# A change to a kernel

A Trainium2 kernel in raw Bass. Each change is traced through the code before it is run; then its result is given, and at the end why.

## The inputs

From the reference program:

~~~python
D_MODEL = 1024
BATCH = 1
SEQ = 256
DEPTH = 2
GRID_W = 64
CTX_LEN = 256
N_MIXERS = 2
N_HEADS = 16
HEAD_DIM = D_MODEL // N_HEADS
NA_KH = 8
NA_KW = 16
NA_QCB = NA_KW
NA_KCB = 2 * NA_KW
WA_KV_HEADS = 4
WA_GROUPS = N_HEADS // WA_KV_HEADS
WA_WINDOW = 128
WA_BLOCK = 128
D_FF = 2816
FFN_RES = 0.5
ROPE_BASE = 10000.0
N_MOD = 9
ALPHA = (2 * DEPTH) ** 0.25
BETA = (8 * DEPTH) ** -0.25
LN_EPS = 1e-5
NEG_INF = -1e30
N_NA_LAYERS = (DEPTH + 1) // 2
N_WA_LAYERS = DEPTH // 2
EPS = 1e-6
FFN_DIM = 1408
Q_BLOCK = 128
SB_HEADS = 4
SB_HEAD_DIM = 64
SB_WIDTH = SB_HEADS * SB_HEAD_DIM
ML_HEADS = 4
ML_HEAD_DIM = 128
ML_WIDTH = ML_HEADS * ML_HEAD_DIM
ML_CHUNK = 128
ML_CONV = 4
ML_FORGET_BIAS_LO = 3.0
ML_FORGET_BIAS_HI = 6.0
MLA_HEADS = 4
MLA_NOPE = 64
MLA_ROPE = 32
MLA_QK = MLA_NOPE + MLA_ROPE
MLA_V = 64
MLA_WIDTH = MLA_HEADS * MLA_V
MLA_Q_RANK = 256
MLA_KV_RANK = 128
ROPE_THETA = 10000.0
N_BRANCH = 3
N_IN = sum(w for _, w in SEGMENTS)
_drawn_inputs = setup_inputs
def setup_inputs(seed=0):
    out = dict(first_inputs(seed))
    for name, value in second_inputs(seed + 1).items():
        if name != "x":
            out[name + "_2"] = value
    return out
def setup_inputs(seed=0):
    import zlib
    import numpy as np
    out = dict(_drawn_inputs(seed))
    spreads = {}
    factors = {'b_mod': 4.81,
     'na_rpb': 8.0,
     'wa_sinks': 8.0,
     'ffn1_norm_2': 4.368,
     'mix_norm_2': 3.165,
     'ml_conv_b_2': 50.69,
     'ml_out_norm_2': 7.252,
     'mla_q_norm_2': 8.0,
     'mla_kv_norm_2': 8.0,
     'mla_q_gain_2': 8.0,
     'mla_k_gain_2': 8.0,
     'ffn2_norm_2': 5.486}
    for name, (base, spread) in spreads.items():
        noise = np.random.default_rng([zlib.crc32(name.encode()), seed]).standard_normal(out[name].shape)
        drawn = base * np.exp(spread * noise) if base else spread * noise
        out[name] = __import__('jax').numpy.asarray(drawn.astype(out[name].dtype))
    for name, factor in factors.items():
        out[name] = (out[name] * factor).astype(out[name].dtype)
    return out
~~~

## The kernel

This version passes the check below. Parts that the changes do not touch are left out, as marked.

~~~python
from contextlib import ExitStack
import numpy as np
import concourse.bass as bass
from concourse import mybir
P = 128
D = 1024
KC = D // P
S = 256
T2 = 2 * S
FF = 2816
HALF = FF // 2
FC = HALF // P
FF2 = 1408
NH = 16
HD = 64
GRID_W = 64
# ... lines 17 to 22 left out
START_CHUNKS = 2 * KC
ALPHA = 4 ** 0.25
ML_H, SB_H, MLA_H = 4, 4, 4
QK = 96
# ... lines 27 to 36 left out
        self.sem, self.name, self.book, self.n = sem, name, book, 0
    def up(self, label=None):
        self.n += 1
        if label is not None:
            self.book[(self.name, label)] = self.n
        return self.sem, 1
    def here(self):
        return self.sem, self.n
    def at(self, *label):
        label = label[0] if len(label) == 1 else label
        if (self.name, label) not in self.book:
            self.book.setdefault("missing", set()).add((self.name, label))
        return self.sem, self.book.get((self.name, label), 1)
def columns(*widths):
    at, out = 0, {}
# ... lines 52 to 62 left out
VEC2, N_VEC2 = columns(("ffn1_norm", KC), ("mix_norm", KC), ("ffn2_norm", KC), ("b_sbq", 2), ("b_sbk", 2),
# ... lines 64 to 72 left out
        at, n = cols[name]
# ... lines 74 to 123 left out
    phases = {}
# ... lines 125 to 147 left out
    for ph in phases.values():
        ph.u0 = u
        u += ph.n
    return phases
def build(nc, A, book):
    phases = plan()
    unit_size = [ph.size for ph in phases.values() for _ in range(ph.n)]
    n_units = len(unit_size)
    ctx, block1, start_mem, ffn1_mem, att_mem, block2, ffn2_mem, mix_mem, merge_mem = (ExitStack() for _ in range(9))
    def sb(name, shape, dt=F32, scope=ctx):
        return scope.enter_context(nc.sbuf_tensor(name, shape, dt))
    def sem(name):
        return ctx.enter_context(nc.semaphore(name))
    def tally(name):
        return Tally(sem(name), name, book)
    banks = ctx.enter_context(nc.psum_tensor("banks", [P, 8, 512], F32))
# ... lines 164 to 167 left out
    squares = sb("squares", [P, 2, T2])
    sums = sb("sums", [P, 2, T2])
    scaled = sb("scaled", [P, 2, T2])
    full_u = sb("full_u", [P, 2, T2])
    rstd = sb("rstd", [P, T2])
# ... lines 173 to 178 stand in the diff
    mod_slot = sb("mod_slot", [P, 2, D], scope=block1)
    sinks = sb("sinks", [P, NH], scope=block1)
    vS1 = sb("vS1", [P, 7, KC, 2], scope=block1)
    vS0 = sb("vS0", [P, 7, KC, 2], scope=block1)
    vG = sb("vG", [P, 6, KC, 2], scope=block1)
# ... lines 184 to 194 left out
    vv = sb("vv", [P, 4, D], scope=att_mem)
    att_mem.close()
    block1.close()
    u2hi = sb("u2hi", [P, KC, S], F32R, scope=block2)
    u2lo = sb("u2lo", [P, KC, S], F32R, scope=block2)
# ... lines 200 to 206 stand in the diff
    rope_s = sb("rope_s", [QK, S], scope=block2)
    f2hi = sb("f2hi", [P, FC, S], F32R, scope=ffn2_mem)
    f2lo = sb("f2lo", [P, FC, S], F32R, scope=ffn2_mem)
    silu_a2 = sb("silu_a2", [P, 2, S], scope=ffn2_mem)
    hidden2 = sb("hidden2", [P, 2, S], scope=ffn2_mem)
# ... lines 212 to 242 left out
        at, n = cols[name]
        return table[:, at:at + n]
    def vec2(l, name, k=0, n=1):
        at = VEC2[name][0] + k
        return v2[:, l, at:at + n]
    ident = c("ident")
    landed = [sem("weights_landed_0"), sem("weights_landed_1")]
    hi_done = sem("weights_hi_done")
    lo_done = sem("weights_lo_done")
    product = sem("product_done")
    evicted = sem("product_evicted")
    mod_landed = [sem("modulation_weights_landed_0"), sem("modulation_weights_landed_1")]
    start_landed = [sem(f"start_modulation_weights_landed_{i}") for i in range(START_CHUNKS // 2)]
    mod_done = sem("modulation_products_done")
    window_loaded = sem("window_tables_loaded")
    crow_loaded = sem("modulation_inputs_loaded")
    inputs_loaded = sem("inputs_loaded")
    block2_loaded = sem("block2_inputs_loaded")
    mla_loaded = sem("mla_weights_loaded")
    bias_loaded = [sem("na_bias_loaded_0"), sem("na_bias_loaded_1")]
# ... lines 263 to 269 stand in the diff
        if u >= 2:
            sp.wait_ge(lo_done, plus(u - 1, 2, it))
        sp.dma_start(raw[u % 2][:, 0:ph.size], A[ph.array][ph.index + i]).then_inc(landed[u % 2], 16)
    def sweep_loads(sp, ph):
        sweep(sp, ph, lambda u, i, it: load(sp, ph, i, u, it))
    after_norm = [ph for name, ph in phases.items() if name.endswith((".in0", ".q", ".z"))]
    split_early = {ph.u0 + 1 for ph in after_norm}
    def split_hi(act, u, it=None, early=False):
        if u >= n_units or (it is None and u in split_early and not early):
            return
        act.wait_ge(landed[u % 2], plus(16 * (u // 2 + 1), 16, it))
        if u >= 2:
            act.wait_ge(product, plus(2 * (u - 1), 4, it))
        act.copy(whi[u % 2][:, 0:unit_size[u]], raw[u % 2][:, 0:unit_size[u]]).then_inc(hi_done, 1)
    def split_lo(dve, u, it=None, early=False):
        if u >= n_units or (it is None and u in split_early and not early):
            return
        n = unit_size[u]
        dve.wait_ge(hi_done, plus(u + 1, 2, it))
        dve.tensor_tensor(wlo[u % 2][:, 0:n], raw[u % 2][:, 0:n], whi[u % 2][:, 0:n].bitcast(F32),
                          ALU.subtract).then_inc(lo_done, 1)
    def sweep(e, ph, one):
        first = min(2, ph.n)
        for i in range(first):
            one(ph.u0 + i, i, None)
        pairs = (ph.n - first - 1) // 2 if ph.n >= 8 else 0
        if pairs:
            with e.Fori(0, pairs) as it:
                for j in range(2):
                    one(ph.u0 + first + j, 2 * it + (first + j), it)
        for i in range(first + 2 * pairs, ph.n):
            one(ph.u0 + i, i, None)
    def start_unit(pe, u, it=None, per=2):
        pe.wait_ge(lo_done, plus(u + 1, per, it))
        if u >= 2:
            pe.wait_ge(evicted, plus(u - 1, per, it))
    def bank(u, half):
        return 2 * (u % 2) + half
    def cols(t, u, k, a, b):
        return t[u % 2][:, k * 256 + a:k * 256 + b]
    def feature_major(pe, u, half, chunks, x_hi, x_lo, T, out=None, arrived=None):
# ... lines 311 to 319 left out
    def first_unit(pe, ph, s, x_hi, x_lo, T):
        u = ph.u0
        start_unit(pe, u)
        for k in range(KC):
            pe.wait_ge(*DVE_.at("u", s, k))
            for v in (u,):
                for half in range(2):
# ... lines 327 to 331 left out
                    if k == KC - 1:
                        mm.then_inc(product, 1)
# ... lines 334 to 342 left out
    def mod_load(pool, n, it=None):
        if n >= START_CHUNKS + 2:
            pool.wait_ge(mod_done, plus(2 * (n - 1), 4, it))
        pool.dma_start(mod_slot[:, n % 2], A["w_mod"][plus(n, 2, it)]).then_inc(mod_landed[n % 2], 16)
# ... lines 347 to 356 left out
    def mod_products(dve, n, it=None, source=None, ready=None):
        source = mod_slot[:, n % 2] if source is None else source
        ready = (mod_landed[n % 2], plus(16 * ((n - START_CHUNKS) // 2 + 1), 32, it)) if ready is None else ready
        dve.wait_ge(*ready)
        flat_mods = mods[:].rearrange("p l m v -> p (l m v)")
        junk = squares[:].rearrange("p a b -> p (a b)")
        for v in range(2):
            if n or v:
                dve.wait_ge(mod_done, plus(2 * n + v, 8, it))
# ... lines 366 to 368 left out
    def start_load(pool, n):
# ... lines 370 to 372 left out
        pool.dma_start(mod_start[:, n % half], A["w_mod"][n]).then_inc(start_landed[n % half], 16)
    def mod_start_dve(dve):
# ... lines 375 to 378 left out
        dve.wait_ge(inputs_loaded, 16 * N_INPUTS)
# ... lines 380 to 385 left out
    def vectors_dve(dve, chunks, *parts):
# ... lines 387 to 389 left out
        at = VEC1["b_mod"][0]
        bias = v1[:, at + first:at + last].rearrange("p (m o) -> p m o", o=1)
        dve.wait_ge(mod_done, 2 * last)
        for v in range(2):
            dve.tensor_tensor(mv[:, :, v:v + 1], mv[:, :, v:v + 1], bias, ALU.add).then_inc(*DVE_.up())
        dve.wait_ge(*DVE_.here())
        for what, s in zip(parts[0::2], parts[1::2]):
            l, j = s // 3, s % 3
            for v in range(2):
# ... lines 399 to 404 left out
                shift, scale, gated_by = (mods[:, l, (3 * j + m) * KC:(3 * j + m + 1) * KC, v] for m in range(3))
# ... lines 406 to 409 left out
                dve.tensor_scalar(s1, scale, 1.0, None, ALU.add).then_inc(*DVE_.up())
# ... lines 411 to 416 left out
                dve.tensor_tensor(s0, s0, shift, ALU.add).then_inc(*DVE_.up())
# ... lines 418 to 428 left out
    def start_act(act):
        act.wait_ge(crow_loaded, 16)
        act.activation(crow[:], crow[:], ACT.Silu).then_inc(*ACT_.up("c silu"))
        split_hi(act, 0)
        split_hi(act, 1, early=True)
    def kinds(T):
        return ((0, 0, S), (1, S, T2)) if T == T2 else ((0, 0, S),)
    def squares_act(act, s, T, source, ccs):
        for cc in ccs:
            act.wait_ge(*source(cc))
            if cc >= 2:
                act.wait_ge(*POOL_.at("sq sum", s, cc - 2))
            act.activation(squares[:, cc % 2, 0:T], h[:, cc, 0:T], ACT.Square).then_inc(*ACT_.up(("sq", s, cc)))
    def sums_pool(pool, s, T, source, mean):
        for cc in range(KC - 2):
# ... lines 444 to 454 left out
            else:
                pool.wait_ge(*POOL_.at("sq sum", s, cc - 1))
                pool.tensor_tensor(sums[:, 1, 0:T], sums[:, 1, 0:T], squares[:, cc % 2, 0:T], ALU.add)\
                    .then_inc(*POOL_.up(("sq sum", s, cc)))
    def means_pe(pe, s, T, source):
        def means(bank_, parts):
            for n, (ready, x) in enumerate(parts):
                pe.wait_ge(*ready)
                mm = pe.matmul(banks[:, bank_, 0:T], c("mean1024"), x, start=(n == 0), stop=(n == len(parts) - 1))
            return mm
        last = (KC - 2, KC - 1)
        if source is not None:
            means(4, [(POOL_.at("sum", s, KC - 3), sums[:, 0, 0:T])] + [(source(cc), h[:, cc, 0:T]) for cc in last])
        means(5, [(POOL_.at("sq sum", s, KC - 3), sums[:, 1, 0:T])]
# ... lines 469 to 475 stand in the diff
        if mean:
            act.activation(var[:, 0:T], banks[:, 4, 0:T], ACT.Square).then_inc(*ACT_.up(("mean2", s)))
            act.wait_ge(*DVE_.at("var", s))
            act.activation(var[:, 0:T], var[:, 0:T], ACT.Ln, bias=c("ln_eps")).then_inc(*ACT_.up())
        else:
            act.activation(var[:, 0:T], banks[:, 5, 0:T], ACT.Ln, bias=c("rms_eps")).then_inc(*ACT_.up())
        act.wait_ge(*ACT_.here())
        act.activation(rstd[:, 0:T], var[:, 0:T], ACT.Exp, scale=-0.5).then_inc(*ACT_.up(("rstd", s)))
    def centre_dve(dve, s, T):
        dve.wait_ge(*ACT_.at("mean2", s))
        dve.tensor_tensor(var[:, 0:T], banks[:, 5, 0:T], var[:, 0:T], ALU.subtract).then_inc(*DVE_.up())
        dve.wait_ge(*DVE_.here())
        dve.tensor_scalar(var[:, 0:T], var[:, 0:T], 0.0, None, ALU.max).then_inc(*DVE_.up(("var", s)))
        for cc in range(KC // 2):
            centre_chunk(dve, s, T, cc)
    def centre_chunk(dve, s, T, cc):
        dve.tensor_tensor(h[:, cc, 0:T], h[:, cc, 0:T], banks[:, 4, 0:T], ALU.subtract)\
            .then_inc(*DVE_.up(("centred", s, cc)))
    def layer_input_act(act, s, T, ready, scale, shift, x_hi, src=None):
        for cc in range(KC):
            if ready is not None:
                act.wait_ge(*ready(cc))
            x = h[:, cc] if src is None else src(cc)
            for kind, a, b in kinds(T):
                args = dict(scale=scale(cc, kind)) | ({} if shift is None else dict(bias=shift(cc, kind)))
                act.activation(x_hi[:, cc, a:b], x[:, a:b], ACT.Identity, **args)\
                    .then_inc(*ACT_.up(("u hi", s, cc)))
# ... lines 503 to 506 left out
            act.activation(full_u[:, cc % 2, 0:S], x[:, 0:S], ACT.Identity, scale=scale(cc, 0),
                           bias=shift(cc, 0)).then_inc(*ACT_.up(("full", s, cc)))
    def full_ctx_pool(pool, s):
        for cc in range(KC):
# ... lines 511 to 513 left out
            pool.tensor_scalar(full_u[:, cc % 2, S:T2], h[:, cc, S:T2], vS1[:, s, cc, 1:2], vS0[:, s, cc, 1:2],
                               ALU.mult, ALU.add).then_inc(*POOL_.up(("full", s, cc)))
    def low_dve(dve, s, T, cc, x_hi, x_lo):
        dve.wait_ge(*ACT_.at("full", s, cc))
        if T == T2:
            dve.wait_ge(*POOL_.at("full", s, cc))
        dve.tensor_tensor(x_lo[:, cc, 0:T], full_u[:, cc % 2, 0:T], x_hi[:, cc, 0:T].bitcast(F32),
                          ALU.subtract).then_inc(*DVE_.up(("u", s, cc)))
    def normed(cc):
        return (scaled, full_u)[cc // 2 % 2][:, cc % 2]
    def low2_dve(dve, s, l, name, cc, x_hi, x_lo):
        dve.wait_ge(*ACT_.at("u hi", s, cc))
# ... lines 526 to 528 left out
    def residual_pool(pool, s, T):
        if s < 5:
            full_ctx_pool(pool, s)
            pool.wait_ge(*POOL_.at("full", s, KC - 1))
        for cc in range(KC):
            pool.wait_ge(*ACT_.at("full", s, cc))
# ... lines 535 to 537 left out
            else:
                pool.tensor_scalar(h[:, cc, 0:T], h[:, cc, 0:T], gA[:, s - 1, cc:cc + 1],
                                   bA[:, s - 1, cc:cc + 1], ALU.mult, ALU.add).then_inc(*POOL_.up(("h", s, cc)))
    def last_evicted(ph):
        return lambda cc: (evicted, ph.u0 + cc // 2 + 1)
# ... lines 543 to 546 left out
    def norm1_dve(dve, s, T):
        if s in TAKES:
            split_lo(dve, TAKES[s].u0 + 1, early=True)
        centre_dve(dve, s, T)
        dve.wait_ge(*ACT_.at("rstd", s))
        for cc in range(KC + 1):
            if cc < KC:
                dve.wait_ge(*DVE_.at("centred", s, cc))
                dve.tensor_tensor(h[:, cc, 0:T], h[:, cc, 0:T], rstd[:, 0:T], ALU.mult)\
                    .then_inc(*DVE_.up(("n", s, cc)))
            if cc < KC // 2:
                centre_chunk(dve, s, T, cc + KC // 2)
            if cc and s < 6:
                low_dve(dve, s, T, cc - 1, uhi, ulo)
    def norm1_act(act, s, T):
        rstd_act(act, s, T, True)
        if s < 6:
            layer_input_act(act, s, T, lambda cc: DVE_.at("n", s, cc), scale1(s), shift1(s), uhi)
            return
        for cc in range(KC):
# ... lines 567 to 572 stand in the diff
        for cc in range(KC + 1):
            if cc < KC:
                if cc >= 4:
                    dve.wait_ge(*DVE_.at("u", s, cc - 4))
                dve.tensor_tensor(normed(cc)[:, 0:S], h[:, cc, 0:S], rstd[:, 0:S], ALU.mult)\
                    .then_inc(*DVE_.up(("n", s, cc)))
            if cc:
                low2_dve(dve, s, l, name, cc - 1, x_hi, x_lo)
    def norm2_act(act, s, l, name, x_hi):
        rstd_act(act, s, S, False)
        layer_input_act(act, s, S, lambda cc: DVE_.at("n", s, cc), lambda cc, kind: vec2(l, name, cc), None,
                        x_hi, src=normed)
    seen, at = {}, 0
    for name, ph in phases.items():
        if ".in" in name:
            seen[name] = at
# ... lines 589 to 599 stand in the diff
                feature_major(pe, u, half, range(KC), x_hi, x_lo, T).then_inc(product, 1)
        sweep(pe, ph, one)
    def ffn_in_act(act, name, T, buf):
        ph = phases[name]
        def one(u, i, it):
            f = seen[name] + u - ph.u0
            split_hi(act, u + 1, it)
            act.wait_ge(product, plus(2 * u + 1, 4, it))
            if u >= 2:
                act.wait_ge(evicted, plus(u - 1, 2, it))
            act.activation(buf["a"][:, u % 2, 0:T], banks[:, bank(u, 0), 0:T], ACT.Silu).then_inc(f_silu, 1)
            act.wait_ge(evicted, plus(u + 1, 2, it))
            act.copy(buf["hi"][:, i, 0:T], buf["full"][:, u % 2, 0:T]).then_inc(f_hi, 1)
        sweep(act, ph, one)
    def ffn_in_dve(dve, name, T, buf):
        ph = phases[name]
        def one(u, i, it):
            f = seen[name] + u - ph.u0
            split_lo(dve, u + 1, it)
            dve.wait_ge(product, plus(2 * u + 2, 4, it))
            dve.wait_ge(f_silu, plus(f + 1, 2, it))
            if f >= 2:
                dve.wait_ge(f_split, plus(f - 1, 2, it))
            dve.tensor_tensor(buf["full"][:, u % 2, 0:T], buf["a"][:, u % 2, 0:T], banks[:, bank(u, 1), 0:T],
                              ALU.mult).then_inc(evicted, 1)
            dve.wait_ge(f_hi, plus(f + 1, 2, it))
            dve.tensor_tensor(buf["lo"][:, i, 0:T], buf["full"][:, u % 2, 0:T],
                              buf["hi"][:, i, 0:T].bitcast(F32), ALU.subtract).then_inc(f_split, 1)
            if it is not None and name in MOD_FIRST:
                for n in range(2):
                    mod_products(dve, MOD_FIRST[name] + 2 * ((u - ph.u0) % 2) + n, it)
        sweep(dve, ph, one)
        vectors_after(dve, name)
    def ffn_out_pe(pe, name, T, buf):
        ph, before = phases[name], seen[name.replace("out", "in")]
        for i in range(ph.n):
            start_unit(pe, ph.u0 + i)
            for half in range(2):
                feature_major(pe, ph.u0 + i, half, range(FC), buf["hi"], buf["lo"], T,
                              arrived=(lambda k: (f_split, before + k + 1)) if i + half == 0 else None)\
                    .then_inc(product, 1)
    def out_pe(pe, name, T, x_hi, x_lo, arrived):
        ph = phases[name]
        for i in range(ph.n):
            start_unit(pe, ph.u0 + i)
            for half in range(2):
                feature_major(pe, ph.u0 + i, half, range(KC), x_hi, x_lo, T,
                              arrived=arrived if i + half == 0 else None).then_inc(product, 1)
    def out_act(act, name, s=None, T=None):
# ... lines 649 to 661 stand in the diff
                if ready is not None:
                    dve.wait_ge(*ready(cc))
                for kind, a, b in kinds(T):
                    ins = dve.scalar_tensor_tensor(h[:, cc, a:b], banks[:, bank(u, half), a:b], gated_by(cc, kind),
                                                   h[:, cc, a:b], ALU.mult, ALU.add)
            ins.then_inc(evicted, 1)
# ... lines 668 to 673 stand in the diff
        after = dict(s=s + 1, T=T)
        if engine == "pe":
            for half in range(2):
                ffn_in_pe(e, f"{tag}.in{half}", s, T, uhi, ulo)
                ffn_out_pe(e, f"{tag}.out{half}", T, WIDE)
            means_pe(e, s + 1, T, last_evicted(phases[f"{tag}.out1"]))
        if engine == "act":
            for half in range(2):
                ffn_in_act(e, f"{tag}.in{half}", T, WIDE)
                out_act(e, f"{tag}.out{half}", **(after if half else {}))
        if engine == "dve":
            for half in range(2):
                ffn_in_dve(e, f"{tag}.in{half}", T, WIDE)
                out_dve(e, f"{tag}.out{half}", T, gate1(s),
                        last_evicted(phases[f"{tag}.out0"]) if half else lambda cc: POOL_.at("h", s, cc))
# ... lines 689 to 731 left out
    def attention_act(act, tag, tiles, y_hi):
        N = len(tiles)
        for n in range(N + 3):
            if n < N:
# ... lines 736 to 739 left out
                act.activation(probs(n)[:, 0:t["n"]], banks[:, score_bank(n), 0:t["n"]], ACT.Exp,
                               bias=small[:, n % 4:n % 4 + 1], accum_out=small[:, 4 + n % 4:5 + n % 4])\
# ... lines 742 to 745 left out
            if 1 <= n <= N:
# ... lines 747 to 751 left out
                act.copy(probs_t[:, m % 2, 0:w], banks[:, 2 + m % 2, 0:w]).then_inc(*ACT_.up((tag, "probs_t", m)))
# ... lines 753 to 778 left out
                        dve.scalar_tensor_tensor(part, part, t["scale"], t["added"], ALU.mult, ALU.add)\
# ... lines 780 to 820 left out
                tiles[-1]["added ready"] = POOL_.at("bias", hd) if t == 0 else None
# ... lines 822 to 850 left out
        for what, T in (("q", Tq), ("k", T2)):
# ... lines 852 to 860 left out
        ph = phases[f"{tag}.v"]
# ... lines 862 to 870 left out
        for what, T, dst, scale in (("q", Tq, qT, HD ** -0.5), ("k", T2, kT, 1.0)):
# ... lines 872 to 879 left out
        ph = phases[f"{tag}.v"]
# ... lines 881 to 899 left out
        ph = phases[f"{tag}.v"]
        e.wait_ge(evicted, ph.u0 + ph.n)
    def wa_rope_pe(pe):
        for j in range(10):
            src = qT[:, j, 0:S] if j < KC else kT[:, j - KC, 0:S]
# ... lines 905 to 920 left out
    def bias_pool(pool):
        pool.wait_ge(mod_done, 2 * (MOD_FIRST["L0.v"] + KC))
        for hd in range(NH + 1):
# ... lines 924 to 927 left out
            if hd >= 1:
                m = hd - 1
                pool.wait_ge(bias_loaded[m % 2], 16 * (m // 2 + 1))
                bias = na_bias[:, m % 2, :].rearrange("p (r c) -> p r c", c=GRID_W)
# ... lines 932 to 935 left out
        ph = phases[f"M{l}.z"]
# ... lines 937 to 952 left out
    def z_act(act, l):
        ph = phases[f"M{l}.z"]
        for i in range(ph.n):
# ... lines 956 to 961 left out
            for half in range(2):
# ... lines 963 to 979 left out
                else:
                    ins = act.activation(kr[HD:QK, :], banks[HD:QK, bank(u, 1), 0:S], ACT.Identity,
                                         bias=vec2(l, "b_kr")[HD:QK])
# ... lines 983 to 987 left out
        for cc in range(KC):
# ... lines 989 to 999 left out
    def z_dve(dve, l):
        ph = phases[f"M{l}.z"]
        for i in range(ph.n):
# ... lines 1003 to 1006 left out
            if i in (2, 7, 8):
                for tile in range(2):
                    dst = sbv[:, tile, :] if i == 2 else mlv[:, tile, (i - 7) * 256:(i - 6) * 256]
# ... lines 1010 to 1023 left out
        ph = phases[f"M{l}.z"]
# ... lines 1025 to 1110 left out
    LF, CUM, FTOT, R_, M_, RMAX, NEGM, EXPARG, EXPS, DEN, RDEN, SS, MNEW, ABS = 0, 1, 2, 3, 4, 5, 6, 7, 9, 11, 13, 14, 15, 16
# ... lines 1112 to 1164 left out
    def ml_act(act, l):
# ... lines 1166 to 1170 left out
        act.activation(ab, ab, ACT.Exp, scale=-1.0).then_inc(*ACT_.up())
        act.wait_ge(*ACT_.here())
        act.activation(ab, ab, ACT.Ln, bias=c("one")).then_inc(*ACT_.up(("ml ln", l)))
# ... lines 1174 to 1184 left out
        for hd in range(4):
            act.activation(full_u[:, 0, hd * P:(hd + 1) * P], banks[:, 0, hd * P:(hd + 1) * P], ACT.Copy,
                           scale=slot(EXPS)[:, hd:hd + 1]).then_inc(*ACT_.up(("ml k end", l)))
# ... lines 1188 to 1195 left out
        act.activation(slot(SS), slot(SS), ACT.Ln, scale=1 / 128, bias=c("rms_eps")).then_inc(*ACT_.up())
        act.wait_ge(*ACT_.here())
        act.activation(slot(SS), slot(SS), ACT.Exp, scale=-0.5).then_inc(*ACT_.up(("ml rms", l)))
# ... lines 1199 to 1202 left out
        tt, up = dve.tensor_tensor, DVE_.up
# ... lines 1204 to 1342 left out
        act.activation(rot, ms, ACT.Ln, bias=c("rms_eps")[0:QK]).then_inc(*ACT_.up())
        act.wait_ge(*ACT_.here())
        act.activation(rot, rot, ACT.Exp, scale=-0.5).then_inc(*ACT_.up(("mla head rms", l)))
        attention_act(act, f"M{l}", mla_tiles(), yhi)
    def mla_dve(dve, l):
        up = DVE_.up
        dve.wait_ge(*ACT_.at("mla rms", l))
        for k in range(3):
            gain = vec2(l, "q_norm", k) if k < 2 else vec2(l, "kv_norm")
# ... lines 1352 to 1370 left out
        ph = phases[f"M{l}.ffn0.out0"]
# ... lines 1372 to 1378 left out
    def rope_tables_dve(dve):
        ang, turns, red = sums[0:QK, 0, 0:S], sums[0:QK, 1, 0:S], (squares[0:QK, 0, 0:S], squares[0:QK, 1, 0:S])
        up, TURN, MAGIC = DVE_.up, 2 * np.pi, float(1.5 * 2 ** 23)
# ... lines 1382 to 1405 left out
        for l in range(2):
            b = vec2(l, "b_sbq", 0, 2)
            dve.tensor_scalar(b, b, HD ** -0.5, None, ALU.mult).then_inc(*up("sbq bias"))
# ... lines 1409 to 1413 left out
        ph = phases[f"M{l}.merge"]
# ... lines 1415 to 1417 left out
    def merge_pe(pe, l):
# ... lines 1419 to 1421 left out
        for g in range(2):
            pe.wait_ge(*DVE_.at(f"M{l}", "out", g))
        def one(u, j, it):
            start_unit(pe, u, it, per=4)
            for half in range(2):
                if j < 3:
                    feature_major(pe, u, half, range(KC), u2hi, u2lo, S).then_inc(product, 1)
                    continue
                b = bank(u, half)
                feature_major(pe, u, half, range(0, 2), yhi, ylo, S, out=banks[:, b, 0:S])
                feature_major(pe, u, half, range(2, 6), yhi, ylo, S, out=banks[:, b, S:2 * S])
                feature_major(pe, u, half, range(6, 8), yhi, ylo, S, out=banks[:, 4 + half, 0:S])\
                    .then_inc(product, 1)
        merge_loop(pe, l, one)
    def split_hi_merge(act, u, it):
        act.wait_ge(landed[u % 2], 16 * (u // 2 + 1) + 32 * it)
        act.wait_ge(product, 2 * (u - 1) + 8 * it)
        act.copy(whi[u % 2][:, 0:KC * 256], raw[u % 2][:, 0:KC * 256]).then_inc(hi_done, 1)
    def merge_act(act, l):
        def one(u, j, it):
            split_hi_merge(act, u + 1, it)
            if j == 3:
                for half in range(2):
                    act.wait_ge(merged_full, 16 * l + 2 * half + 2 + 4 * it)
                    ins = act.copy(mhi[:, 2 * it + half, :], gated[:, half, 0, :])
                    ins.then_inc(merged_hi, 1)
                return
            if j == 0:
                act.wait_ge(evicted, u + 4 * it)
            for half in range(2):
                act.wait_ge(product, 2 * u + half + 1 + 8 * it)
                at = VEC2["b_gates"][0] + 8 * j + half
                ins = act.activation(gate[:, 2 * j + half, :], banks[:, bank(u, half), 0:S], ACT.Sigmoid,
                                     bias=v2[:, l, bass.ds(at + 2 * it, 1)])
            ins.then_inc(evicted, 1)
        merge_loop(act, l, one)
    merged_hi = sem("merged_hi_done")
    merged_lo = sem("merged_lo_done")
    merged_full = sem("merged_full_done")
    gated_done = sem("branches_gated")
    def merge_dve(dve, l):
        def one(u, j, it):
            dve.wait_ge(hi_done, u + 2 + 4 * it)
            v = (u + 1) % 2
            dve.tensor_tensor(wlo[v][:, 0:KC * 256], raw[v][:, 0:KC * 256], whi[v][:, 0:KC * 256].bitcast(F32),
                              ALU.subtract).then_inc(lo_done, 1)
            if j < 3:
                return
            dve.wait_ge(evicted, u + 4 * it)
            for half in range(2):
                dve.wait_ge(product, 2 * u + half + 1 + 8 * it)
                for b in range(3):
                    src = banks[:, bank(u, half), b * S:(b + 1) * S] if b < 2 else banks[:, 4 + half, 0:S]
                    ins = dve.tensor_tensor(gated[:, half, b, :], gate[:, 2 * b + half, :], src, ALU.mult)
                    if b < 2 or half == 0:
                        ins.then_inc(gated_done, 1)
                    else:
                        ins.then_inc(evicted, 1)
            for half in range(2):
                dve.wait_ge(merged_hi, 8 * l + half + 1 + 2 * it)
                dve.tensor_tensor(mlo[:, 2 * it + half, :], gated[:, half, 0, :],
                                  mhi[:, 2 * it + half, :].bitcast(F32), ALU.subtract).then_inc(merged_lo, 1)
        merge_loop(dve, l, one)
    def merge_pool(pool, l):
        pool.wait_ge(*POOL_.here())
        u = phases[f"M{l}.merge"].u0 + 3
        with pool.Fori(0, 4) as it:
            for half in range(2):
                if half == 0:
                    pool.wait_ge(gated_done, 20 * l + 3 + 5 * it)
                else:
                    pool.wait_ge(evicted, u + 1 + 4 * it)
                pool.tensor_tensor(gated[:, half, 0, :], gated[:, half, 0, :], gated[:, half, 1, :], ALU.add)\
                    .then_inc(merged_full, 1)
                pool.wait_ge(merged_full, 16 * l + 2 * half + 1 + 4 * it)
                pool.tensor_tensor(gated[:, half, 0, :], gated[:, half, 0, :], gated[:, half, 2, :], ALU.add)\
                    .then_inc(merged_full, 1)
    block = ctx.enter_context(nc.Block())
    @block.sync
    def _(sp):
        sp.dma_start(crow[:], A["crow"]).then_inc(crow_loaded, 16)
        sp.dma_start(v1[:], A["vec1"]).then_inc(inputs_loaded, 16)
# ... lines 1504 to 1509 stand in the diff
                sweep_loads(sp, ph)
                sp.wait_ge(evicted, out.u0 + out.n)
                sp.dma_start(w_q[:], A["mla_wq_up"][l]).then_inc(mla_loaded, 16)
                sp.dma_start(w_kv[:], A["mla_wkv_up"][l]).then_inc(mla_loaded, 16)
                continue
            sweep_loads(sp, ph)
        sp.wait_ge(evicted, n_units)
        sp.dma_start(A["out"], h[:, :, 0:S]).then_inc(stored, 16)
        sp.wait_ge(stored, 16)
    @block.tensor
    def _(pe):
        block1_ffn("pe", pe, "L0.ffn0", 0, T2)
# ... lines 1522 to 1524 left out
        out_pe(pe, "L0.wo", T2, uhi, ulo, lambda k: DVE_.at("L0", "out", k))
        means_pe(pe, 2, T2, last_evicted(phases["L0.wo"]))
        block1_ffn("pe", pe, "L0.ffn1", 2, T2)
        block1_ffn("pe", pe, "L1.ffn0", 3, T2)
        qkv_pe(pe, "L1", 4, S)
        qkv_done(pe, "L1")
        wa_rope_pe(pe)
        attention_pe(pe, "L1", wa_tiles())
        out_pe(pe, "L1.wo", S, uhi, ulo, lambda k: DVE_.at("L1", "out", k))
        means_pe(pe, 5, S, last_evicted(phases["L1.wo"]))
# ... lines 1535 to 1541 stand in the diff
            z_pe(pe, l, s + 1)
            sb_pe(pe, l)
            ml_pe(pe, l)
# ... lines 1545 to 1551 stand in the diff
    def _(act):
        start_act(act)
        act.wait_ge(*DVE_.at("shift", 1))
        layer_input_act(act, 0, T2, None, scale1(0), shift1(0), uhi)
        block1_ffn("act", act, "L0.ffn0", 0, T2)
        norm1_act(act, 1, T2)
        qkv_act(act, "L0", T2)
        attention_act(act, "L0", na_tiles(), uhi)
        out_act(act, "L0.wo", 2, T2)
        norm1_act(act, 2, T2)
        block1_ffn("act", act, "L0.ffn1", 2, T2)
        norm1_act(act, 3, T2)
        block1_ffn("act", act, "L1.ffn0", 3, T2)
        norm1_act(act, 4, T2)
        qkv_act(act, "L1", S)
        attention_act(act, "L1", wa_tiles(), uhi)
# ... lines 1568 to 1584 stand in the diff
                rope_tables_act(act)
            z_act(act, l)
            sb_act(act, l)
            ml_act(act, l)
# ... lines 1589 to 1596 stand in the diff
        mod_start_dve(dve)
        split_lo(dve, 0)
        split_lo(dve, 1, early=True)
        for cc in range(KC):
            low_dve(dve, 0, T2, cc, uhi, ulo)
        block1_ffn("dve", dve, "L0.ffn0", 0, T2)
        norm1_dve(dve, 1, T2)
        qkv_dve(dve, "L0")
        attention_dve(dve, "L0", na_tiles(), uhi, ulo)
        out_dve(dve, "L0.wo", T2, gate1(1), lambda cc: POOL_.at("h", 1, cc))
        norm1_dve(dve, 2, T2)
        block1_ffn("dve", dve, "L0.ffn1", 2, T2)
        norm1_dve(dve, 3, T2)
        block1_ffn("dve", dve, "L1.ffn0", 3, T2)
        norm1_dve(dve, 4, T2)
        qkv_dve(dve, "L1")
        wa_rope_dve(dve)
        attention_dve(dve, "L1", wa_tiles(), uhi, ulo)
# ... lines 1615 to 1626 stand in the diff
                rope_tables_dve(dve)
            z_dve(dve, l)
            sb_dve(dve, l)
# ... lines 1630 to 1639 stand in the diff
            start_load(pool, n)
        residual_pool(pool, 0, T2)
        block1_ffn("pool", pool, "L0.ffn0", 0, T2)
        residual_pool(pool, 1, T2)
        for what in "qkv":
            mod_loads(pool, f"L0.{what}")
        bias_pool(pool)
        sums_pool(pool, 2, T2, last_evicted(phases["L0.wo"]), True)
        residual_pool(pool, 2, T2)
        block1_ffn("pool", pool, "L0.ffn1", 2, T2)
        residual_pool(pool, 3, T2)
        block1_ffn("pool", pool, "L1.ffn0", 3, T2)
        pool.wait_ge(mod_done, 2 * MOD_CHUNKS)
        pool.dma_start(window_tables, A["const_wa"]).then_inc(window_loaded, 16)
# ... lines 1654 to 1742 left out
def kernel(**inputs):
# ... lines 1744 to 1747 left out
    for _ in range(2):
        nc = bacc.Bacc("TRN2", target_bir_lowering=False, num_devices=1)
        A, arrays = {}, {}
        for name, a in laid.items():
            arrays[f"in_{name}"] = a
            A[name] = nc.dram_tensor(f"in_{name}", a.shape, mybir.dt.from_np(a.dtype), kind="ExternalInput").ap()
        A["out"] = nc.dram_tensor("out", (P, KC, S), F32, kind="ExternalOutput").ap()
# ... lines 1755 to 1759 left out
~~~

## The check

Each version is built for the chip and then run in the instruction-level simulator with its race detector on. The run must end, and the outputs must be finite and agree with the reference within bounds. A version can fail by a data race, a semaphore race, a deadlock, NaN or inf, wrong values, a read of memory that it has not written, or a refusal by the build. The simulator fills memory that was never written with NaN and refuses most reads of bytes that still belong to an earlier tile. The race detector takes semaphore waits and drains, with what follows from them, as order. Queue order serves between TensorE's matmuls and transposes, except in the row-tile case below; on another engine it does not order a compute instruction's write after an earlier compute instruction's read, whatever the distance. It also counts as data races, when nothing orders them, two engines on one PSUM bank and 32-partition quadrant, reads included; two matmuls from different row tiles of one tiling mode into one bank and quadrant; and two Pool instructions in which different Q7 cores both read or both write the same 16 partitions, the cores being counted from each operand's start partition. A wait on an engine's compute instruction covers its earlier compute instructions. Most reads of SBUF or PSUM bytes last written under another tensor's name are refused, padding included.

## Change 1, to the kernel above

~~~diff
--- before.py
+++ after.py
@@ -173,6 +173,9 @@
     var = sums[:, 0]
     k1 = sb("k1", [P, N_CONST1])
     small = sb("small", [P, 160])
+    v2 = sb("v2", [P, 2, N_VEC2])
+    vX1 = sb("vX1", [P, KC])
+    vX0 = sb("vX0", [P, KC])
     v1 = sb("v1", [P, N_VEC1], scope=block1)
     mods = sb("mods", [P, 2, N_MOD * KC, 2], scope=block1)
     crow = sb("crow", [P, 2, D], scope=block1)
@@ -200,7 +203,6 @@
     yhi = sb("yhi", [P, KC, S], F32R, scope=block2)
     ylo = sb("ylo", [P, KC, S], F32R, scope=block2)
     k2 = sb("k2", [P, N_CONST2], scope=block2)
-    v2 = sb("v2", [P, 2, N_VEC2], scope=block2)
     rows2 = sb("rows2", [P, 2, N_ROW2], scope=block2)
     positions = sb("positions", [QK, S], I32, scope=block2)
     rope_c = sb("rope_c", [QK, S], scope=block2)
@@ -263,7 +265,9 @@
     stored = sem("output_stored")
     f_silu, f_hi, f_split = sem("ffn_silu_done"), sem("ffn_hidden_hi_done"), sem("ffn_hidden_split_done")
     PE_, ACT_, DVE_, POOL_ = tally("pe_step"), tally("act_step"), tally("dve_step"), tally("pool_step")
-    N_INPUTS, N_BLOCK2 = 4, 4
+    f_scaled, f_full = sem("ffn_gate_scaled"), sem("ffn_hidden_done")
+    vec2_loaded = sem("block2_vectors_loaded")
+    N_INPUTS, N_BLOCK2 = 4, 3
     def plus(x, k, it):
         return x if it is None else x + k * it
     def load(sp, ph, i, u, it):
@@ -469,7 +473,7 @@
               + [(ACT_.at("sq", s, cc), squares[:, cc % 2, 0:T]) for cc in last]).then_inc(*PE_.up(("means", s)))
     TAKES = {s: ph for s, ph in zip([x for x in range(6)] + list(range(7, 13)), after_norm)}
     def rstd_act(act, s, T, mean):
-        if s in TAKES:
+        if s in TAKES and s != 7:
             split_hi(act, TAKES[s].u0 + 1, early=True)
         act.preload_act_table_set("natural_log_exp_and_others")
         act.wait_ge(*PE_.at("means", s))
@@ -567,6 +571,49 @@
             act.wait_ge(*DVE_.at("n", s, cc))
             act.activation(h[:, cc, 0:T], h[:, cc, 0:T], ACT.Identity, scale=vS1[:, s, cc, 0:1],
                            bias=vS0[:, s, cc, 0:1]).then_inc(*ACT_.up(("h", s, cc)))
+    FOLDED = {7: (0, "ffn1_norm"), 9: (0, "ffn2_norm"), 10: (1, "ffn1_norm"), 12: (1, "ffn2_norm")}
+    def folded_hi_act(act, s, cc):
+        l, name = FOLDED[s]
+        act.activation(u2hi[:, cc, 0:S], h[:, cc, 0:S], ACT.Identity, scale=vec2(l, name, cc))\
+            .then_inc(*ACT_.up(("u hi", s, cc)))
+    def folded_lo_dve(dve, s, cc):
+        l, name = FOLDED[s]
+        dve.wait_ge(*ACT_.at("u hi", s, cc))
+        dve.scalar_tensor_tensor(u2lo[:, cc, 0:S], h[:, cc, 0:S], vec2(l, name, cc),
+                                 u2hi[:, cc, 0:S].bitcast(F32), ALU.mult, ALU.subtract)\
+            .then_inc(*DVE_.up(("u", s, cc)))
+    def last_norm1_dve(dve, s):
+        l, name = FOLDED[s + 1]
+        at = VEC2[name][0]
+        split_lo(dve, TAKES[s + 1].u0 + 1, early=True)
+        gain = v2[:, l, at:at + KC]
+        dve.wait_ge(vec2_loaded, 16)
+        dve.tensor_tensor(vX1[:], vS1[:, s, :, 0], gain, ALU.mult).then_inc(*DVE_.up())
+        dve.tensor_tensor(vX0[:], vS0[:, s, :, 0], gain, ALU.mult).then_inc(*DVE_.up(("vX", s)))
+        centre_dve(dve, s, S)
+        dve.wait_ge(*ACT_.at("rstd", s))
+        for cc in range(KC + 1):
+            if cc < KC:
+                dve.wait_ge(*DVE_.at("centred", s, cc))
+                dve.tensor_tensor(h[:, cc, 0:S], h[:, cc, 0:S], rstd[:, 0:S], ALU.mult)\
+                    .then_inc(*DVE_.up(("n", s, cc)))
+            if cc < KC // 2:
+                centre_chunk(dve, s, S, cc + KC // 2)
+            if cc:
+                k = cc - 1
+                dve.wait_ge(*ACT_.at("u hi", s + 1, k))
+                dve.tensor_scalar(h[:, k, 0:S], h[:, k, 0:S], vS1[:, s, k, 0:1], vS0[:, s, k, 0:1],
+                                  ALU.mult, ALU.add).then_inc(*DVE_.up(("h", s, k)))
+                dve.wait_ge(*DVE_.at("h", s, k))
+                folded_lo_dve(dve, s + 1, k)
+    def last_norm1_act(act, s):
+        split_hi(act, TAKES[s + 1].u0 + 1, early=True)
+        rstd_act(act, s, S, True)
+        act.wait_ge(*DVE_.at("vX", s))
+        for cc in range(KC):
+            act.wait_ge(*DVE_.at("n", s, cc))
+            act.activation(u2hi[:, cc, 0:S], h[:, cc, 0:S], ACT.Identity, scale=vX1[:, cc:cc + 1],
+                           bias=vX0[:, cc:cc + 1]).then_inc(*ACT_.up(("u hi", s + 1, cc)))
     def norm2_dve(dve, s, l, name, x_hi, x_lo):
         split_lo(dve, TAKES[s].u0 + 1, early=True)
         dve.wait_ge(*ACT_.at("rstd", s))
@@ -589,11 +636,49 @@
             at += ph.n
     WIDE = dict(hi=fhi, lo=flo, a=silu_a, full=hidden)
     NARROW = dict(hi=f2hi, lo=f2lo, a=silu_a2, full=hidden2)
+    folded_seen, at = {}, 0
+    for name in ("M0.ffn0.in0", "M0.ffn1.in0", "M1.ffn0.in0", "M1.ffn1.in0"):
+        folded_seen[name] = at
+        at += phases[name].n
+    def folded_in_act(act, name, buf):
+        ph = phases[name]
+        def one(u, i, it):
+            f, g = seen[name] + u - ph.u0, folded_seen[name] + u - ph.u0
+            split_hi(act, u + 1, it)
+            act.wait_ge(f_scaled, plus(g + 1, 2, it))
+            act.activation(buf["a"][:, u % 2, 0:S], buf["a"][:, u % 2, 0:S], ACT.Silu).then_inc(f_silu, 1)
+            act.wait_ge(f_full, plus(g + 1, 2, it))
+            act.copy(buf["hi"][:, i, 0:S], buf["full"][:, u % 2, 0:S]).then_inc(f_hi, 1)
+        sweep(act, ph, one)
+    def folded_in_dve(dve, name, s, buf):
+        ph = phases[name]
+        def one(u, i, it):
+            f, g = seen[name] + u - ph.u0, folded_seen[name] + u - ph.u0
+            split_lo(dve, u + 1, it)
+            if u == ph.u0:
+                dve.wait_ge(*ACT_.at("rstd", s))
+            dve.wait_ge(product, plus(2 * u + 2, 4, it))
+            if f >= 2:
+                dve.wait_ge(f_split, plus(f - 1, 2, it))
+            dve.tensor_tensor(buf["a"][:, u % 2, 0:S], banks[:, bank(u, 0), 0:S], rstd[:, 0:S], ALU.mult)\
+                .then_inc(f_scaled, 1)
+            dve.tensor_tensor(buf["full"][:, u % 2, 0:S], banks[:, bank(u, 1), 0:S], rstd[:, 0:S], ALU.mult)\
+                .then_inc(evicted, 1)
+            dve.wait_ge(evicted, plus(u + 1, 2, it))
+            dve.wait_ge(f_silu, plus(f + 1, 2, it))
+            dve.tensor_tensor(buf["full"][:, u % 2, 0:S], buf["a"][:, u % 2, 0:S], buf["full"][:, u % 2, 0:S],
+                              ALU.mult).then_inc(f_full, 1)
+            dve.wait_ge(f_hi, plus(f + 1, 2, it))
+            dve.tensor_tensor(buf["lo"][:, i, 0:S], buf["full"][:, u % 2, 0:S],
+                              buf["hi"][:, i, 0:S].bitcast(F32), ALU.subtract).then_inc(f_split, 1)
+        sweep(dve, ph, one)
     def ffn_in_pe(pe, name, s, T, x_hi, x_lo):
         ph = phases[name]
         def one(u, i, it):
             if ph in after_norm and u == ph.u0:
                 first_unit(pe, ph, s, x_hi, x_lo, T)
+                if s in FOLDED:
+                    means_pe(pe, s, S, None)
                 return
             start_unit(pe, u, it)
             for half in range(2):
@@ -649,13 +734,20 @@
         ph = phases[name]
         for i in range(ph.n):
             split_hi(act, ph.u0 + i + 1)
+            if s in FOLDED:
+                for cc in (2 * i, 2 * i + 1):
+                    act.wait_ge(*last_evicted(ph)(cc))
+                    folded_hi_act(act, s, cc)
             if s is not None:
                 squares_act(act, s, T, last_evicted(ph), (2 * i, 2 * i + 1))
-    def out_dve(dve, name, T, gated_by, ready):
+    def out_dve(dve, name, T, gated_by, ready, s=None):
         ph = phases[name]
         for i in range(ph.n):
             u = ph.u0 + i
             split_lo(dve, u + 1)
+            if s in FOLDED and i:
+                for cc in (2 * i - 2, 2 * i - 1):
+                    folded_lo_dve(dve, s, cc)
             for half in range(2):
                 cc = 2 * i + half
                 dve.wait_ge(product, 2 * u + half + 1)
@@ -668,6 +760,10 @@
             if name in MOD_FIRST:
                 for n in range(2):
                     mod_products(dve, MOD_FIRST[name] + 2 * i + n)
+        if s in FOLDED:
+            for cc in (KC - 2, KC - 1):
+                folded_lo_dve(dve, s, cc)
+            split_lo(dve, TAKES[s].u0 + 1, early=True)
     def gate1(s):
         return lambda cc, kind: vG[:, s, cc, kind:kind + 1]
     def block1_ffn(engine, e, tag, s, T):
@@ -1504,6 +1600,7 @@
         sp.dma_start(k1[:], A["const1"]).then_inc(inputs_loaded, 16)
         sp.dma_start(sinks[:], A["wa_sinks"]).then_inc(inputs_loaded, 16)
         sp.dma_start(h[:], A["x"]).then_inc(inputs_loaded, 16)
+        sp.dma_start(v2[:], A["vec2"]).then_inc(vec2_loaded, 16)
         for name, ph in phases.items():
             if name in ("M0.z", "M1.z"):
                 out, l = phases[name.replace("z", "ffn0.out0")], int(name[1])
@@ -1535,7 +1632,6 @@
         block1_ffn("pe", pe, "L1.ffn1", 5, S)
         for l in range(2):
             s = 7 + 3 * l
-            means_pe(pe, s, S, None)
             ffn_in_pe(pe, f"M{l}.ffn0.in0", s, S, u2hi, u2lo)
             ffn_out_pe(pe, f"M{l}.ffn0.out0", S, NARROW)
             means_pe(pe, s + 1, S, None)
@@ -1545,7 +1641,6 @@
             mla_pe(pe, l)
             merge_pe(pe, l)
             out_pe(pe, f"M{l}.wo", S, mhi, mlo, lambda k: (merged_lo, 8 * l + k + 1))
-            means_pe(pe, s + 2, S, None)
             ffn_in_pe(pe, f"M{l}.ffn1.in0", s + 2, S, u2hi, u2lo)
             ffn_out_pe(pe, f"M{l}.ffn1.out0", S, NARROW)
     @block.scalar
@@ -1568,17 +1663,14 @@
         out_act(act, "L1.wo", 5, S)
         norm1_act(act, 5, S)
         block1_ffn("act", act, "L1.ffn1", 5, S)
-        norm1_act(act, 6, S)
-        act.wait_ge(*ACT_.at("h", 6, KC - 1))
-        for dst, src in ((k2, "const2"), (v2, "vec2"), (rows2, "rows2"), (positions, "positions")):
+        last_norm1_act(act, 6)
+        squares_act(act, 7, S, lambda cc: DVE_.at("h", 6, cc), range(KC))
+        for dst, src in ((k2, "const2"), (rows2, "rows2"), (positions, "positions")):
             act.dma_start(dst[:], A[src]).then_inc(block2_loaded, 16)
-        squares_act(act, 7, S, lambda cc: ACT_.at("h", 6, cc), range(KC))
         for l in range(2):
             s = 7 + 3 * l
-            if l == 0:
-                act.wait_ge(block2_loaded, 16 * N_BLOCK2)
-            norm2_act(act, s, l, "ffn1_norm", u2hi)
-            ffn_in_act(act, f"M{l}.ffn0.in0", S, NARROW)
+            rstd_act(act, s, S, False)
+            folded_in_act(act, f"M{l}.ffn0.in0", NARROW)
             out_act(act, f"M{l}.ffn0.out0", s + 1, S)
             norm2_act(act, s + 1, l, "mix_norm", u2hi)
             if l == 0:
@@ -1589,8 +1681,8 @@
             mla_act(act, l)
             merge_act(act, l)
             out_act(act, f"M{l}.wo", s + 2, S)
-            norm2_act(act, s + 2, l, "ffn2_norm", u2hi)
-            ffn_in_act(act, f"M{l}.ffn1.in0", S, NARROW)
+            rstd_act(act, s + 2, S, False)
+            folded_in_act(act, f"M{l}.ffn1.in0", NARROW)
             out_act(act, f"M{l}.ffn1.out0", *((s + 3, S) if l == 0 else ()))
     @block.vector
     def _(dve):
@@ -1615,12 +1707,11 @@
         out_dve(dve, "L1.wo", S, gate1(4), lambda cc: POOL_.at("h", 4, cc))
         norm1_dve(dve, 5, S)
         block1_ffn("dve", dve, "L1.ffn1", 5, S)
-        norm1_dve(dve, 6, S)
+        last_norm1_dve(dve, 6)
         for l in range(2):
             s = 7 + 3 * l
-            norm2_dve(dve, s, l, "ffn1_norm", u2hi, u2lo)
             half_gate = lambda cc, kind: 0.5
-            ffn_in_dve(dve, f"M{l}.ffn0.in0", S, NARROW)
+            folded_in_dve(dve, f"M{l}.ffn0.in0", s, NARROW)
             out_dve(dve, f"M{l}.ffn0.out0", S, half_gate, None)
             norm2_dve(dve, s + 1, l, "mix_norm", u2hi, u2lo)
             if l == 0:
@@ -1630,10 +1721,9 @@
             ml_dve(dve, l)
             mla_dve(dve, l)
             merge_dve(dve, l)
-            out_dve(dve, f"M{l}.wo", S, lambda cc, kind: 1.0, None)
-            norm2_dve(dve, s + 2, l, "ffn2_norm", u2hi, u2lo)
-            ffn_in_dve(dve, f"M{l}.ffn1.in0", S, NARROW)
-            out_dve(dve, f"M{l}.ffn1.out0", S, half_gate, None)
+            out_dve(dve, f"M{l}.wo", S, lambda cc, kind: 1.0, None, s + 2)
+            folded_in_dve(dve, f"M{l}.ffn1.in0", s + 2, NARROW)
+            out_dve(dve, f"M{l}.ffn1.out0", S, half_gate, None, s + 3 if l == 0 else None)
     @block.gpsimd
     def _(pool):
         for n in range(START_CHUNKS):
~~~

### Trace

1. The hunks, in order.
   - `v2` moves from `block2` to the permanent scope. `vX1`, `vX0` `[P, KC]` are new.
   - `f_scaled`, `f_full` and `vec2_loaded` are new semaphores, and `N_BLOCK2` goes from 4 to 3.
   - `rstd_act` skips its early split for s = 7.
   - `FOLDED`, `folded_hi_act`, `folded_lo_dve`, `last_norm1_dve` and `last_norm1_act` are new. They touch `u2hi`, `u2lo`, `h`.
   - `folded_in_act` and `folded_in_dve` apply `rstd` after the product. `ffn_in_pe` issues `means_pe` (bank 5) after the first unit.
   - `out_act` and `out_dve` make the next input during eviction.
   - `sp` loads `v2` early. ACT loads three tables instead of four and loses its `block2_loaded` wait. The callers follow.

2. Who writes `v2` before its first read? `sp.dma_start(v2[:], A["vec2"]).then_inc(vec2_loaded, 16)` does, and DVE waits `vec2_loaded, 16` before building `vX1` and `vX0`. ACT waits `DVE_.at("vX", s)` before anything of layer 7, so its later `vec2` reads are covered. The name `v2` is no longer overlaid. Permanent growth is 64 bytes plus one small table; the total cannot be formed.

3. `u2hi` belongs to `block2`, which reuses `block1` bytes, and it is now written while `vS1` and `vS0` are live. Are they overwritten? Counting from the common base, `u2hi` and `u2lo` are 8*256*4 = 8192 bytes each and end at 16384. `block1` has `v1`, `mods` (1152), `crow` (8192), `mod_slot` (8192) and `sinks` (64) before `vS1`, so `vS1` starts at 17600 or later. The overlay hits only `v1`, `mods`, `crow` and `mod_slot`, whose modulation work ends before `mod_done` reaches `2 * MOD_CHUNKS`, which Pool awaits after L1.ffn0. The gains survive until DVE has used them.

4. `last_norm1`, chunk 0: DVE writes n(6,0); ACT waits it and writes `u2hi[0]` from n*vX1+vX0. DVE at cc = 1 waits `u hi` (7,0), rewrites `h[0]`, waits its own "h", then forms h*gain - hi. ACT's read of n precedes the overwrite by that wait. Chunk 4 is the same. At cc = 8, k = 7 closes the list with no chunk missing. `squares_act(7)` waits DVE "h" for each chunk, so it squares the final value.

5. The table DMAs now follow `squares_act`. ACT has by then waited "h" (6,7), which covers DVE's last reads of `vS1` and `vS0`. PE finished reading `uhi` before the evictions behind layer 6. Overwriting the old block is ordered.

6. Does the circle ACT, DVE, PE deadlock at s = 7? `split_hi` of u0+1 is issued before `rstd_act(6)` and needs products only through unit u0-1. DVE's matching `split_lo` follows. PE runs unit u0 once `u(7,k)` arrives, then means(7), whose squares come from ACT without any product of u0. ACT's `rstd` follows and releases `folded_in_dve`. Unit u0+2 alone needs evicted u0+1. No circle forms.

7. At s = 9, DVE trip i = 1 first waits `split_lo(u+1)`, whose hi half ACT issues after its trip 0. ACT's trip 0 needs evicted u0+1, which DVE's trip 0 gives. `split_hi(u0+2)` needs `product` 2*(u0+1), the end of unit u0. At the end DVE takes chunks 6 and 7, then waits the early hi split made at the start of `rstd_act(9)`. ACT reaches that after squares, which depend on Pool only. The s = 10 and 12 calls match, and `None in FOLDED` is false on the last.

8. Is `u2hi` still read by PE when ACT writes it at s = 9? ACT waits an eviction of `wo`, DVE waited a `wo` product, and the Trainium skill states that MATMULs start and complete in program order. Merge reads are finished.

9. `folded_in`, with 11 units (1408/128): i = 0, 1 straight, four loop trips for 2 to 9, then 10. For i = 0, `f_scaled` reaches g+1, ACT applies Silu in place, `f_silu` reaches f+1, DVE multiplies, `f_full` reaches g+1, ACT copies, `f_hi` lets DVE subtract. For i = 4 (it = 1) each count is the i = 2 count plus 2, with `product` plus 4. For i = 10 the straight values continue. From i = 2 on, the slot `u % 2` was last used at f-2, and `f_split >= f-1` covers DVE's and ACT's reads of it. `evicted` is raised after DVE has read both banks, in its own order, so PE's overwrite is covered.

10. Could means(s) overwrite bank 5 while it is read? At s = 7 the last reader, `centre_dve(6)`, precedes the "u" waits of `first_unit`. At s = 9 it is merge on DVE, before a `wo` product. At s = 10 it is ACT's Ln of s = 9, behind the whole FFN. The `rstd` that `folded_in_dve` reads is rewritten only after its evictions.

11. Are the values right? A per-token `rstd` commutes with the contraction, and the gain is in `u2hi + u2lo`. Silu sees the scaled half, and the other half is scaled before the product. Each DVE operation reads at most one PSUM tensor, and the hi halves keep F32R.

12. The removed `act.wait_ge(block2_loaded, 16 * N_BLOCK2)` goes with k2, rows2 and positions. Does another engine wait for them? The bodies of `rope_tables_dve` and its neighbours, both the reads and any wait, are left out. The diff keeps `N_BLOCK2` and lowers it to 3, which matches three loads of 16 and fits a remaining waiter at 48. No printed line reads these tables without a wait, but no printed line shows that wait either. This stays the open point.

13. Weighing. The riskiest new access is ACT's `u2hi` write over `block1`, closed by the byte count of step 3 and the "n" and "vX" waits. The printed semaphores, slots and banks agree. The unprinted consumers of the three tables leave a possible data race. The forecast is a pass, with that reservation.

Verdict before the run: it passes the check (chance of passing: 60 in 100).

### Result

The version passed the check. It also gave the right result on a Trainium2 chip.

## Why change 1 passed

A near version deadlocked:

~~~text
DeadlockException: Deadlock detected!
simulate(): machine quiescent with 52 timeline(s) still parked — deadlock:
  core 0 I-14891: parked on SemWait { wait: SyncWait { sync_type: semaphore, id: 130, ant_name: Some("dve_step"), wait_mode: sem_ge_imm, wait_value: Some(714), wait_reg: None }, receive_overhead_ns: 8 }
  core 0 I-19371: parked on SemWait { wait: SyncWait { sync_type: semaphore, id: 102, ant_name: Some("weights_hi_done"), wait_mode: sem_ge_imm, wait_value: Some(148), wait_reg: None }, receive_overhead_ns: 7 }
[cut]
~~~

From that version to this one:

~~~diff
--- before.py
+++ after.py
@@ -608,6 +608,6 @@
                 folded_lo_dve(dve, s + 1, k)
     def last_norm1_act(act, s):
+        split_hi(act, TAKES[s + 1].u0 + 1, early=True)
         rstd_act(act, s, S, True)
-        split_hi(act, TAKES[s + 1].u0 + 1, early=True)
         act.wait_ge(*DVE_.at("vX", s))
         for cc in range(KC):
~~~

`last_norm1_dve` opens with `split_lo(dve, TAKES[s + 1].u0 + 1, early=True)`, which waits on `hi_done`, and only later calls `centre_dve`, which raises `("var", s)`. On ACT, `rstd_act(act, s, S, True)` waits `DVE_.at("var", s)`. Hunk 4 adds `and s != 7`, so `rstd_act` no longer makes this early split for s = 7. `last_norm1_act` must make it instead, and places `split_hi(act, TAKES[s + 1].u0 + 1, early=True)` above `rstd_act`. Its own waits are on loaded weights and on products through unit u0-1, not on DVE's new steps, so DVE's split is released and "var" follows.

The near version has the two ACT lines swapped. ACT then waits for "var" before it issues the split that DVE needs first. The message fits: `dve_step` 714 is likely ACT at "var", and `weights_hi_done` 148 is likely DVE's split of unit 147, since the wait is u + 1. It names semaphores, not source lines.

The rule comes from the code: a split on ACT must precede any ACT wait on a DVE step placed after the matching split. The earlier kernel kept it by calling `split_hi` first in `rstd_act`. The chip run was right; the near version on a chip is not run.

The trace in hindsight. Step 6 decided it: it notes the split "issued before `rstd_act(6)`" and finds no circle, but it never names the "var" wait that makes this placement necessary.

Step 7, "squares, which depend on Pool only": `squares_act` also waits `source(cc)`, here DVE's `evicted`. DVE has made those evictions by then, so no circle follows.

Step 2, "before anything of layer 7": the layer's early `split_hi` precedes the "vX" wait; the `vec2` reads are still covered.

Step 3, "ends before `mod_done` reaches `2 * MOD_CHUNKS`": `vectors_dve` waits `mod_done, 2 * last` and only then adds the bias from `v1` into `mods`, so that work comes after the count. It stands on DVE ahead of "vX", which ACT awaits before it writes `u2hi`, so the overlay is still ordered.

The byte sum 17600, the 11-unit sweep and its counts recount correctly. Step 12 rests on left-out lines; the pass settles its doubt for the checker.

To carry over. When an early weight split moves between functions on one engine, compare its place with each wait on the partner engine, and, for a wait that stands ahead of it, check that the partner's matching split does not stand before the step that this wait needs.
